# A change to a kernel

A Trainium2 kernel in Tile. Each change is traced through the code before it is run; then its result is given, and at the end why.

## The inputs

From the reference program:

~~~python
D_MODEL = 1024
BATCH = 1
SEQ = 1024
DEPTH = 1
CTX_LEN = 256
GRID_W = 64
MLA_HEADS = 8
NOPE_DIM = 64
ROPE_DIM = 32
V_DIM = 64
QK_DIM = NOPE_DIM + ROPE_DIM
Q_LORA = 256
KV_LORA = 128
MLA_WIDTH = MLA_HEADS * V_DIM
F_GROUPS = 4
F_GROUP_DIM = 128
F_WIDTH = F_GROUPS * F_GROUP_DIM
D_MIX = MLA_WIDTH + F_WIDTH
IN_SPLITS = (Q_LORA, KV_LORA, ROPE_DIM, MLA_WIDTH, F_WIDTH, F_WIDTH)
D_IN = sum(IN_SPLITS)
ROPE_BASE = 10000.0
Q_BLOCK = 128
LN_EPS = 1e-6
DEEPNORM_ALPHA = (2.0 * DEPTH) ** 0.25
DEEPNORM_BETA = (8.0 * DEPTH) ** -0.25
kernel_name = "hybrid_mla_fnet_prefix_block"
_drawn_inputs = setup_inputs
def setup_inputs(seed: int = 0) -> dict:
    key = jax.random.key(seed)
    ks = jax.random.split(key, 20)
    f32 = jnp.float32
    nrm = lambda k, shape, s: jax.random.normal(k, shape, f32) * s
    return {
        "x": nrm(ks[0], (BATCH, SEQ, D_MODEL), 1.0),
        "c": nrm(ks[1], (BATCH, D_MODEL), 1.0),
        "ctx": nrm(ks[2], (BATCH, CTX_LEN, D_MODEL), 1.0),
        "c_ctx": nrm(ks[3], (D_MODEL,), 1.0),
        "w_ada": nrm(ks[4], (DEPTH, D_MODEL, 3 * D_MODEL), 0.5 * D_MODEL ** -0.5),
        "b_ada": nrm(ks[5], (DEPTH, 3 * D_MODEL), 0.02),
        "w_in": nrm(ks[6], (DEPTH, D_MODEL, D_IN), D_MODEL ** -0.5),
        "b_in": nrm(ks[7], (DEPTH, D_IN), 0.02),
        "q_norm_g": 1.0 + nrm(ks[8], (DEPTH, Q_LORA), 0.02),
        "w_q_up": nrm(ks[9], (DEPTH, Q_LORA, MLA_HEADS * QK_DIM), Q_LORA ** -0.5),
        "kv_norm_g": 1.0 + nrm(ks[10], (DEPTH, KV_LORA), 0.02),
        "w_kv_up": nrm(ks[11], (DEPTH, KV_LORA, MLA_HEADS * (NOPE_DIM + V_DIM)), KV_LORA ** -0.5),
        "w_fourier": nrm(ks[12], (DEPTH, F_WIDTH, F_WIDTH), F_WIDTH ** -0.5),
        "b_fourier": nrm(ks[13], (DEPTH, F_WIDTH), 0.02),
        "w_out": nrm(ks[14], (DEPTH, D_MIX, D_MODEL), DEEPNORM_BETA * D_MIX ** -0.5),
        "b_out": nrm(ks[15], (DEPTH, D_MODEL), 0.02),
        "post_ln_g": 1.0 + nrm(ks[16], (DEPTH, D_MODEL), 0.02),
        "post_ln_b": nrm(ks[17], (DEPTH, D_MODEL), 0.02),
    }
def setup_inputs(seed=0):
    import zlib
    import numpy as np
    out = dict(_drawn_inputs(seed))
    spreads = {}
    factors = {'ctx': 8.0,
     'c_ctx': 8.0,
     'b_ada': 8.0,
     'b_in': 8.0,
     'q_norm_g': 8.0,
     'w_q_up': 8.0,
     'kv_norm_g': 8.0,
     'w_kv_up': 3.114,
     'b_fourier': 64.0,
     'b_out': 22.193,
     'post_ln_g': 7.963,
     'post_ln_b': 8.226}
    for name, (base, spread) in spreads.items():
        noise = np.random.default_rng([zlib.crc32(name.encode()), seed]).standard_normal(out[name].shape)
        drawn = base * np.exp(spread * noise) if base else spread * noise
        out[name] = __import__('jax').numpy.asarray(drawn.astype(out[name].dtype))
    for name, factor in factors.items():
        out[name] = (out[name] * factor).astype(out[name].dtype)
    return out
~~~

## The kernel

This version passes the check below. Parts that the changes do not touch are left out, as marked.

~~~python
import math
from contextlib import ExitStack
import numpy as np
import concourse.bass as bass
import concourse.tile as tile
from concourse import mybir
from concourse.masks import make_identity
from concourse._compat import with_exitstack
F32 = mybir.dt.float32
F32R = mybir.dt.float32r
F16 = mybir.dt.float16
I32 = mybir.dt.int32
AF = mybir.ActivationFunctionType
ALU = mybir.AluOpType
AX = mybir.AxisListType
ET = mybir.EngineType
PSUM = bass.MemoryType.PSUM
P = 128
D = 1024
T = 1024
TC = 256
HEADS = 8
QK = 96
EPS = 1e-6
ALPHA = 2.0 ** 0.25
SCALE = 1.0 / math.sqrt(QK)
# ... lines 27 to 34 stand in the diff
LO_CUTS = (((0, 1280, 'p'),), ((0, 1280, 'p'),))
# ... lines 36 to 50 stand in the diff
BP = False
BQ = {"0": False, "1": True, "v": "v"}['0']
BV = False
BACC = {'dynamic_dma_scratch_size': int('1024')}
LIFT = 15.0 * math.log(2.0)
@with_exitstack
def tile_hybrid_block(ctx: ExitStack, tc: tile.TileContext, a, out, dbg=None):
    nc = tc.nc
    const = ctx.enter_context(tc.tile_pool(name="const", bufs=1))
    big = ctx.enter_context(tc.tile_pool(name="big", bufs=NU4))
    small = ctx.enter_context(tc.tile_pool(name="small", bufs=2))
    def u4(shape, dt, name):
        return big.tile(shape, dt, tag="u4", name=name)
    def u5(shape, dt, name):
        return pools["e"].tile(shape, dt, tag="E", name=name, bufs=EB)
    pools = {}
    def tr(name):
        return pools["tr"].tile([P, 512], F32, tag="tr", name=name)
    def split(hi, lo, src, eng=None):
        nc.gpsimd.tensor_scalar(out=hi, in0=src, scalar1=1.0, scalar2=0.0, op0=ALU.mult, op1=ALU.add)
        (eng or nc.vector).tensor_tensor(out=lo, in0=src, in1=hi.bitcast(F32), op=ALU.subtract)
    rest = []
    def hi_v(hi, lo, src):
        nc.vector.tensor_scalar(out=hi, in0=src, scalar1=1.0, scalar2=0.0, op0=ALU.mult, op1=ALU.add)
        rest.append((hi, lo, src))
    def lo_v():
        hi, lo, src = rest.pop()
        nc.vector.tensor_tensor(out=lo, in0=src, in1=hi.bitcast(F32), op=ALU.subtract)
    def value(hi):
        return hi.bitcast(F32) if hi.dtype == F32R else hi
    def split_ps(hi, lo, ps, scale=None):
        if scale is None:
            nc.scalar.activation(out=hi, in_=ps, func=AF.Copy)
            nc.vector.tensor_tensor(out=lo, in0=ps, in1=value(hi), op=ALU.subtract)
        else:
            nc.scalar.activation(out=hi, in_=ps, func=AF.Copy, scale=scale)
            nc.vector.scalar_tensor_tensor(out=lo, in0=ps, scalar=scale, in1=value(hi),
                                           op0=ALU.mult, op1=ALU.subtract)
    def rsqrt(y, v, n):
        hv = small.tile([P, n], F32, tag="rs_v", name="rs_v")
        t = small.tile([P, n], F32, tag="rs_t", name="rs_t")
        nc.scalar.activation(out=t, in_=v, func=AF.Sqrt, bias=eps)
        nc.vector.tensor_scalar(out=hv, in0=v, scalar1=EPS, scalar2=-0.5, op0=ALU.add, op1=ALU.mult)
        nc.vector.reciprocal(out=y, in_=t)
        if n == 1:
            nc.vector.scalar_tensor_tensor(out=t, in0=y, scalar=hv, in1=y, op0=ALU.mult, op1=ALU.mult)
        else:
            nc.vector.tensor_tensor(out=t, in0=y, in1=y, op=ALU.mult)
            nc.vector.tensor_tensor(out=t, in0=t, in1=hv, op=ALU.mult)
        nc.vector.scalar_tensor_tensor(out=y, in0=t, scalar=1.5, in1=y, op0=ALU.add, op1=ALU.mult)
# ... lines 101 to 105 left out
    def dump(name, ap):
        if dbg is not None and name in dbg:
            nc.sync.dma_start(out=dbg[name], in_=ap)
    def mm3(ps, pairs, start=True):
        n = len(pairs)
        for i, (sh, sl, mh, ml) in enumerate(pairs):
            nc.tensor.matmul(ps, lhsT=sh, rhs=mh, start=(start and i == 0), stop=False)
            nc.tensor.matmul(ps, lhsT=sh, rhs=ml, start=False, stop=False)
            nc.tensor.matmul(ps, lhsT=sl, rhs=mh, start=False, stop=(i == n - 1))
# ... lines 115 to 121 left out
    ident = const.tile([P, P], F32, name="ident")
    make_identity(nc, ident)
    sel4 = const.tile([P, 4], F32, name="sel4")
    nc.vector.tensor_tensor(out=sel4[:, 0:2], in0=ident[:, 0:2], in1=ident[:, 32:34], op=ALU.add)
    nc.vector.tensor_tensor(out=sel4[:, 2:4], in0=ident[:, 64:66], in1=ident[:, 96:98], op=ALU.add)
    tr_ctx, ps_ctx, start_ctx = ExitStack(), ExitStack(), ExitStack()
    pools["tr"] = tr_ctx.enter_context(tc.tile_pool(name="ps_tr", bufs=3, space=PSUM, reuse_waits="tile"))
    pools["mm"] = ps_ctx.enter_context(tc.tile_pool(name="ps_mm", bufs=5, space=PSUM, reuse_waits="tile"))
    init = start_ctx.enter_context(tc.tile_pool(name="init", bufs=int("18"), reuse_waits="tile"))
    sc32 = init.tile([P, 8, 32], F32, tag="sc32", name="sc32", bufs=1)
    nc.vector.memset(sc32, 0.0)
    nc.scalar.activation(out=sc32[:, :, 0:2], in_=cc.rearrange("p (k t) -> p k t", t=2), func=AF.Silu)
    def i4(shape, name):
        return init.tile(shape, F32, tag="i4", name=name)
    def mm(name):
        return pools["mm"].tile([P, 512], F32, tag="mm", name=name)
    x_t = [None] * 8
    def load_x(t):
        x_t[t] = i4([P, D], f"x{t}")
        nc.sync.dma_start(out=x_t[t], in_=a["x"][t * P:(t + 1) * P, :])
    w_in = a["w_in"].rearrange("(k p) c -> p k c", p=P)
    class WBlock:
        def __init__(self, col, late=False):
            self.late, self.col, self.hi, self.lo, self.raw = late, col, [None] * 8, [None] * 8, [None] * 2
# ... lines 146 to 148 left out
        def load_half(self, kh):
            raw = i4([P, 4, 256], f"wr{self.col}_{kh}") if self.late else u4([P, 4, 256], F32, f"wr{self.col}_{kh}")
            nc.sync.dma_start(out=raw, in_=w_in[:, 4 * kh:4 * kh + 4, self.col:self.col + 256])
            self.raw[kh] = raw
        def split(self, kh, act=False, k0=0, k1=4):
            if k0 == 0:
                self.parts = (u4([P, 4, 256], F32R, f"wh{self.col}_{kh}"),
                              u4([P, 4, 256], F32R, f"wl{self.col}_{kh}"))
            hi, lo = self.parts
            (split_ps if act else split)(hi[:, k0:k1], lo[:, k0:k1], self.raw[kh][:, k0:k1])
            for k in range(k0, k1):
                self.hi[4 * kh + k] = hi[:, k, :]
                self.lo[4 * kh + k] = lo[:, k, :]
    class WPack:
        def __init__(self, col):
            self.col, self.raw = col, {}
            self.blocks = [WBlock(col + 256 * b) for b in range(3)]
        def load(self, kh, i):
            raw = self.raw[kh, i] = u4([P, 4, 256], F32, f"wr{kh}{i}")
            for k in range(4):
                b0, b1 = max(0, 4 * i - 3 * k), min(3, 4 * i + 4 - 3 * k)
                if b0 < b1:
                    p0 = 3 * k + b0 - 4 * i
                    nc.sync.dma_start(out=raw[:, p0:p0 + b1 - b0, :].rearrange("p b c -> p (b c)"),
                                      in_=w_in[:, 4 * kh + k, self.col + 256 * b0:self.col + 256 * b1])
        def split(self, kh, i, how=None, p0=0, p1=4):
            if p0 == 0:
                self.parts = (u4([P, 4, 256], F32R, f"wh{kh}{i}"), u4([P, 4, 256], F32R, f"wl{kh}{i}"))
            hi, lo = self.parts
            (how or split)(hi[:, p0:p1], lo[:, p0:p1], self.raw[kh, i][:, p0:p1])
            for p in range(p0, p1):
                k, b = divmod(4 * i + p, 3)
                self.blocks[b].hi[4 * kh + k] = hi[:, p, :]
                self.blocks[b].lo[4 * kh + k] = lo[:, p, :]
    mod = const.tile([P, 8, 4], F32, name="mod")
    w_mod = a["w_ada"].rearrange("(k p) (s c) -> p k s c", p=P, s=3)
    GROUPS = [(i,) for i in range(8)]
    ada, ada_ps, ada_rows = {}, {}, {}
    def load_group(g):
# ... lines 188 to 190 left out
        for k0 in range(0, 8, kk):
            w = i4([P, kk, 2, n], f"wada{g}_{k0}")
            for j in range(2):
                nc.sync.dma_start(out=w[:, :, j], in_=w_mod[:, k0:k0 + kk, j, c0:c0 + n])
            for i in range(kk):
                ada[g, k0 + i] = w[:, i]
    def ada_mms(g):
        n = P * len(GROUPS[g])
        ps = ada_ps[g] = tr(f"ada{g}")
# ... lines 200 to 204 left out
        row = small.tile([P, 256], F32, tag="h", name="row", bufs=4)
        nc.scalar.activation(out=row[:, 0:n], in_=ps[:, 0:n], func=AF.Copy)
        ada_rows[g] = row
    def ada_out(g):
        row, pt, m = ada_rows[g], ada_ps[g][:, 256:264], len(GROUPS[g])
        for i in range(m):
            nc.tensor.matmul(pt[:, 4 * i:4 * i + 4], lhsT=row[:, i * P:(i + 1) * P], rhs=sel4, start=True, stop=True)
        pv = pt[:, 0:4 * m].rearrange("p (i j) -> p i j", j=4)
        d0 = GROUPS[g][0]
        dts = slice(d0, d0 + m)
        nc.vector.tensor_tensor(out=mod[:, dts, 0:2], in0=pv[:, :, 0:2],
                                in1=bada[:, d0:d0 + m].unsqueeze(2).to_broadcast([P, m, 2]), op=ALU.add)
        nc.vector.scalar_tensor_tensor(out=mod[:, dts, 2:4], in0=pv[:, :, 2:4], scalar=1.0,
                                       in1=bada[:, 8 + d0:8 + d0 + m].unsqueeze(2).to_broadcast([P, m, 2]),
                                       op0=ALU.add, op1=ALU.add)
# ... lines 220 to 238 left out
    def modulate(tiles, dt, which, hi, lo):
        n = len(tiles) * P
        pt = tr(f"h{which}_{dt}")
# ... lines 242 to 252 left out
    def fm_mms(ps, w, m, half, ks, parts=range(3)):
        cs = slice(m * P, (m + 1) * P)
# ... lines 255 to 260 left out
    def x_tr(half, dt, ts=range(4)):
        if ts[0] == 0:
            xps[half, dt] = tr(f"x{half}_{dt}")
        pt = xps[half, dt]
        for t in ts:
            nc.tensor.transpose(pt[:, t * P:(t + 1) * P], x_t[4 * half + t][:, dt * P:(dt + 1) * P], ident)
    def x_out(half, dt):
        if (half, dt // 2) not in xnT:
            shape, name = [P, 2, 512], f"xnT{half}{dt // 2}"
# ... lines 270 to 291 left out
    def fin(half, dt, gs, parts=range(3)):
# ... lines 293 to 298 left out
    def fin_out(half, g):
        ps, hs, bias = fps[g, half], slice(512 * half, 512 * half + 512), bfm[:, 4 + g:5 + g]
# ... lines 301 to 436 left out
    def load_wt():
        for k2 in range(4):
            raw = i4([P, 2, 416], f"wtr{k2}")
            nc.sync.dma_start(out=raw, in_=w_in[:, 2 * k2:2 * k2 + 2, 0:416])
            wtr.append(raw)
    for b in range(1, 4):
# ... lines 443 to 450 left out
        else:
            for k2 in range(4):
                hi = u4([P, 2, 416], F32R, f"wth{k2}")
                lo = u4([P, 2, 416], F32R, f"wtl{k2}")
# ... lines 455 to 504 left out
    def normalise(t0, t1):
# ... lines 506 to 515 left out
        for t in range(t0, t1, 2):
            src, dst = psb[t // 2][:, :, 384:416], kr[:, t:t + 2, 64:96]
# ... lines 518 to 521 left out
    def latents_t(hf):
        cs = slice(512 * hf, 512 * hf + 512)
        for kt in range(2):
            pt = tr(f"qt{kt}{hf}")
# ... lines 526 to 528 left out
        pt = tr(f"ckt{hf}")
# ... lines 530 to 540 left out
    for kt in range(2):
        raw = u4([P, 768], F32, f"wqr{kt}")
        nc.sync.dma_start(out=raw, in_=a["w_q_up"][kt * P:(kt + 1) * P, :])
        hi = u4([P, 768], F32R, f"wqh{kt}")
        lo = u4([P, 768], F32R, f"wql{kt}")
# ... lines 546 to 585 left out
    def q_mms(t, hg):
        sl = slice(t * P, (t + 1) * P)
        ps = mm(f"qup{t}{hg}")
        cs = slice(384 * hg, 384 * hg + 384)
# ... lines 590 to 598 left out
    with tc.manual_schedule(engines={ET.PE}):
# ... lines 600 to 604 left out
        pt = tr("cktc")
# ... lines 606 to 610 left out
        pools["e"] = mid_ctx.enter_context(tc.tile_pool(name="epool", bufs=2, reuse_waits="tile"))
        qpool = mid_ctx.enter_context(tc.tile_pool(name="qpool", bufs=2, reuse_waits="tile"))
        q_sb = [qpool.tile([P, 4, 8, QK], F32, tag="q", name=f"q_sb{i}") for i in range(2)]
        def tables(nm, NK):
            tabs = []
            for ty in range(2):
                raw = u4([P, 4, NK], F32, f"{nm}r{ty}")
                nc.sync.dma_start(out=raw, in_=a[nm][ty])
                hi, lo = u4([P, 4, NK], F32R, f"{nm}h{ty}"), u4([P, 4, NK], F32R, f"{nm}l{ty}")
# ... lines 620 to 650 left out
    def evac(hi, lo, ps, pool, scale=None):
# ... lines 652 to 670 left out
    def build_kt(pair, c, pool):
        ms = slice(pair * P, (pair + 1) * P)
        n = 512 if c < 2 else 256
        pt = tr(f"kt{pair}{c}")
        src = ((ck_hi[:, 512 * c:512 * c + 512], ck_lo[:, 512 * c:512 * c + 512]) if c < 2
               else (ckc[:, 0, :], ckc[:, 1, :]))
        mm3(pt[:, 0:n], [(wk[:, 0, ms], wk[:, 1, ms], *src)])
        for e in range(2):
            s = (2 * pair + e) % NSET
            if c < 2:
                hi, lo = KTh[s][0:64, 512 * c:512 * c + 512], KTl[s][0:64, 512 * c:512 * c + 512]
            else:
                hi, lo = KTc[s][0:64, 0, :], KTc[s][0:64, 1, :]
            evac(hi, lo, pt[64 * e:64 * e + 64, 0:n], pool)
    V = {}
    def build_v(grp, i2, pool):
        if grp == 0 and i2 % 2 == 0:
            V[grp, i2 // 2] = u4([P, 2, 2, 4, 2, 64], F16, f"V{grp}{i2}")
        elif i2 == 0:
# ... lines 690 to 692 left out
        pt = tr(f"v{grp}{i2}")
        for i in range(2):
            mm3(pt[:, 256 * i:256 * i + 256],
# ... lines 696 to 698 left out
        evac(vt[:, :, 0, :], vt[:, :, 1, :], pt.rearrange("p (a c) -> p a c", c=64), pool)
    QTs = {}
    def build_qt(h, half, pool):
        pt = tr(f"qh{h}{half}")
        for i in range(4):
            nc.tensor.transpose(pt[0:QK, i * P:(i + 1) * P], q_sb[h // 4][:, h % 4, 4 * half + i, :], ident)
        QT = u4([P, 2, 512], F32R, f"QT{h}{half}")
        evac(QT[0:QK, 0, :], QT[0:QK, 1, :], pt[0:QK, :], pool, -SCALE)
        QTs[h, half] = QT
    NSET = 3
    KTh, KTl, KTc = [], [], []
    def key_rope():
        for s in range(NSET):
            KTh.append(u4([P, T], F32R, f"KTh{s}"))
            KTl.append(u4([P, T], F32R, f"KTl{s}"))
            if s == 0:
                c0 = u4([P, 2, 2, TC], F32R, "KTc0")
        KTc.extend([c0[:, 0], c0[:, 1], ckc_k1[:, 1]])
        for hf in range(3):
            n = 4 if hf < 2 else 2
            pt = tr(f"krt{hf}")
            for i in range(n):
                nc.tensor.transpose(pt[0:96, i * P:(i + 1) * P], kr[:, 4 * hf + i, :], ident)
            if hf < 2:
                cs = slice(512 * hf, 512 * hf + 512)
                split_ps(KTh[0][64:96, cs], KTl[0][64:96, cs], pt[64:96, :])
            else:
                split_ps(KTc[0][64:96, 0, :], KTc[0][64:96, 1, :], pt[64:96, 0:256])
    def key_rope_copy(s):
        for dst, src in ((KTh[s], KTh[0]), (KTl[s], KTl[0]), (KTc[s], KTc[0])):
            nc.sync.dma_start(out=dst[64:96].bitcast(F32), in_=src[64:96].bitcast(F32))
    mixf = gf
    pqs = []
    for par in range(2):
        pq = []
        for nt in range(4):
# ... lines 735 to 740 left out
            else:
                if nt % 2 == 0:
                    t2 = pools["e"].tile([P, 2, 2, 2, 4, 64], F32R, tag="ET", name=f"pqs{par}{nt}", bufs=ETB)
                t = t2[:, nt % 2]
            pv = ps.rearrange("p (g t c) -> p t g c", t=2, c=64)
            split_ps(t[:, :, 0], t[:, :, 1], pv)
# ... lines 747 to 749 left out
    nyq = pools["e"].tile([72, 2, 258], F32R, tag="EH", name="nyq", bufs=EHB)
    nc.gpsimd.memset(nyq.bitcast(F32), 0.0)
    wn = pools["e"].tile([72, 2, 512], F32R, tag="EH", name="wn", bufs=EHB)
    for rows, to in ((slice(0, 64), 0), (slice(64, 72), 1)):
        nc.gpsimd.tensor_scalar(out=wn[rows, to], in0=wnr[rows], scalar1=1.0, scalar2=0.0, op0=ALU.mult, op1=ALU.add)
    nc.vector.tensor_tensor(out=wn[64:72, 0], in0=wnr[64:72], in1=wn[64:72, 1].bitcast(F32), op=ALU.subtract)
# ... lines 756 to 761 left out
    for par, NK in enumerate((258, 256)):
# ... lines 763 to 766 left out
        if par == 1:
            tabs.append(tables("to", NK))
# ... lines 769 to 771 left out
        else:
            both = pools["e"].tile([P, 2, 2, 2, NK], F32R, tag="ET", name="ABT1", bufs=ETB)
            AT, BT = both[:, 0], both[:, 1]
        NT_ = nyq[:, par]
        for ty, dst in ((0, AT), (1, BT)):
            tab = tabs[par][ty]
            for gp in range(2):
                ps = mm(f"pd{par}{ty}{gp}")
                cs = slice(P * gp, P * gp + P)
                mm3(ps[:, 0:NK], [(pq[nt][:, ty, 0, cs], pq[nt][:, ty, 1, cs], *tab[nt]) for nt in range(4)])
                split_ps(dst[:, gp, 0, :], dst[:, gp, 1, :], ps[:, 0:NK])
            if ty == 0:
                ps = mm(f"pn{par}")
                for nt in range(4):
                    rows = pq[nt].rearrange("p t h c -> p (t h c)")[:, 512:1024:64]
                    for hl in range(2):
                        nc.tensor.matmul(ps[0:8, 0:NK], lhsT=rows, rhs=tab[nt][hl], start=(nt == 0 and hl == 0),
                                         stop=(nt == 3 and hl == 1))
                for r in (0, 64):
                    nc.scalar.activation(out=NT_[r:r + 8, 0:NK], in_=ps[0:8, 0:NK], func=AF.Copy)
                nc.vector.tensor_tensor(out=NT_[32:40, 0:NK], in0=ps[0:8, 0:NK], in1=value(NT_[0:8, 0:NK]), op=ALU.subtract)
        four.append((AT, BT, NT_))
        if par == 0:
            wsq = small.tile([P, 512], F32R, tag="h", name="wsq", bufs=4)
            nc.scalar.activation(out=wsq, in_=wkr[:, 1, :], func=AF.Square, scale=kg)
            ones = small.tile([P, P], F32R, tag="h", name="ones", bufs=4)
# ... lines 798 to 804 left out
            nc.vector.tensor_scalar(out=vp, in0=vp, scalar1=1e-18, scalar2=2.0 ** -10, op0=ALU.max, op1=ALU.mult)
            nc.vector.tensor_single_scalar(out=vp.bitcast(I32), in_=vp.bitcast(I32), scalar=0x7F800000, op=ALU.bitwise_and)
            nc.vector.reciprocal(out=vscale[:, 1], in_=vp)
        if par == 1:
            vrow = mm("vrow")
            dg = small.tile([P, 512], F32R, tag="h", name="dg", bufs=4)
            for b in range(4):
                nc.vector.tensor_scalar_mul(dg[:, b * P:(b + 1) * P], ident, vscale[:, 1, b:b + 1])
            nc.tensor.matmul(vrow, lhsT=ones, rhs=dg, start=True, stop=True)
            nc.vector.tensor_tensor(out=wkr[:, 1, :], in0=wkr[:, 1, :], in1=vrow, op=ALU.mult)
            split(wv[:, 0, :], wv[:, 1, :], wkr[:, 1, :])
    def fourier_out(par, m, alloc):
        AT, BT, NT_ = four[par]
        NK = (258, 256)[par]
        ms = slice(m * P, (m + 1) * P)
        pa, pb = alloc(f"pa{par}{m}"), alloc(f"pb{par}{m}")
        nc.tensor.matmul(pa[:, 0:NK], lhsT=wn[:, 0, ms], rhs=NT_[:, 0:NK], start=True, stop=False)
        mm3(pa[:, 0:NK], [(wp_hi[:, gp, ms], wp_lo[:, gp, ms], AT[:, gp, 0, :], AT[:, gp, 1, :])
                          for gp in range(2)], False)
        mm3(pb[:, 0:NK], [(wm_hi[:, gp, ms], wm_lo[:, gp, ms], BT[:, gp, 0, :], BT[:, gp, 1, :])
                          for gp in range(2)])
        ta = small.tile([P, 512], F32, tag="h", name="ta", bufs=4)
        nc.scalar.activation(out=ta[:, 0:NK], in_=pa[:, 0:NK], func=AF.Identity, bias=bfo[:, m:m + 1])
        mf = mixf[m]
        if par == 0:
            outs = ((slice(0, 513, 2), 0, 257, ALU.subtract), (slice(1022, 512, -2), 1, 256, ALU.add))
        else:
            outs = ((slice(1, 512, 2), 0, 256, ALU.subtract), (slice(1023, 512, -2), 0, 256, ALU.add))
        for ks, r0, r1, op in outs:
            tf = small.tile([P, 512], F32, tag="h", name="tf", bufs=4)
            nc.vector.tensor_tensor(out=tf[:, r0:r1], in0=ta[:, r0:r1], in1=pb[:, r0:r1], op=op)
            nc.gpsimd.tensor_tensor(out=mf[:, ks], in0=tf[:, r0:r1], in1=mf[:, ks], op=ALU.mult)
        return ta
    if KR == 0:
        first_keys()
    for par, NK in enumerate((258, 256)):
        for m in range(4 if par == 0 else 2):
            ta = fourier_out(par, m, mm)
# ... lines 843 to 851 stand in the diff
            self.grp, self.e = self.h // 4, self.h % 2
# ... lines 853 to 858 stand in the diff
            return QT[0:QK, 0, qs], QT[0:QK, 1, qs]
        def s_lat(self, j, c):
# ... lines 861 to 875 stand in the diff
                nc.scalar.activation(out=self.mx[:, j:j + 1], in_=self.mx[:, 2 + j:3 + j], func=AF.Identity, bias=lift)
            else:
                {"v": nc.vector, "p": nc.gpsimd}[BIA].tensor_scalar(out=self.mx[:, j:j + 1], in0=self.mx[:, 2 + j:3 + j], scalar1=LIFT, scalar2=0.0,
                                    op0=ALU.add, op1=ALU.add)
        def exp(self, j):
            qt = 2 * self.pr + j
            nc.scalar.activation(out=self.E[j], in_=self.E[j], func=AF.Exp, scale=-1.0, bias=self.mx[:, j:j + 1],
                                 accum_out=sums[self.h][:, qt:qt + 1])
        def hi(self, j):
            self.EH[j] = pools["e"].tile([P, 2, 1280], F16, tag="EH", name="EH", bufs=EHB)
            for c0, c1, eng in (HI_LAST if self.n >= NLAST else HI_CUTS)[j]:
                o, i = self.EH[j][:, 0, c0:c1], self.E[j][:, c0:c1]
                if eng == "a":
                    nc.scalar.activation(out=o, in_=i, func=AF.Copy)
                else:
                    {"v": nc.vector, "p": nc.gpsimd}[eng].tensor_scalar(out=o, in0=i, scalar1=1.0, scalar2=0.0,
                                                                        op0=ALU.mult, op1=ALU.add)
        def lo(self, j):
            for c0, c1, eng in (LO_LAST if self.n >= NLAST else LO_CUTS)[j]:
# ... lines 895 to 903 stand in the diff
            po = self.po[:, 0:256]
            tiles = self.ET.rearrange("p j t q -> p (j t) q")
# ... lines 906 to 912 stand in the diff
                    else:
                        g = kt % 2
                        nc.tensor.matmul(po[64 * g:64 * g + 64], lhsT=v[:, 0], rhs=e, start=False,
                                         stop=(kt >= 8), tile_position=(0, 64 * g))
        def pv_top(self):
            mine, other = self.rows()
            self.pvt = small.tile([P, 512], F32, tag="h", name="pvt", bufs=4)
            nc.scalar.activation(out=self.pvt[mine, 0:256], in_=self.po[other, 0:256], func=AF.Copy)
            if RP:
                nc.scalar.activation(out=self.pvt[mine, 256:512], in_=self.po[mine, 0:256], func=AF.Copy)
        def rows(self):
            e = self.e
            return slice(64 * e, 64 * e + 64), slice(64 - 64 * e, 128 - 64 * e)
        def pv_out(self):
            mine, other = self.rows()
            (nc.gpsimd if RP else nc.vector).tensor_tensor(
                out=ats[self.h // 2][mine, 256 * self.pr:256 * self.pr + 256],
                in0=self.pvt[mine, 256:512] if RP else self.po[mine, 0:256], in1=self.pvt[mine, 0:256], op=ALU.add)
    ats, sums, rinv, rbs = {}, {}, {}, {}
    def sum_rows(h):
        rinv[h] = small.tile([P, 8], F32, tag="ri", name="ri", bufs=3)
        nc.vector.reciprocal(out=rinv[h], in_=sums[h])
    def finish_rows(pair, half):
        rb = small.tile([P, 4, 2, 64], F32, tag="h", name="rb", bufs=4)
        for e in range(2):
            o, i = rb[:, :, e, :], rinv[2 * pair + e][:, 4 * half:4 * half + 4].unsqueeze(2).to_broadcast([P, 4, 64])
            if RBE == "a":
                nc.scalar.activation(out=o, in_=i, func=AF.Copy)
            else:
                nc.gpsimd.tensor_scalar(out=o, in0=i, scalar1=1.0, scalar2=0.0, op0=ALU.mult, op1=ALU.add)
        rbs[pair, half] = rb
    def finish_pair(pair, half):
        hs = slice(512 * half, 512 * half + 512)
        rb = rbs[pair, half]
        pt = tr(f"r{pair}{half}")
        for i in range(4):
            nc.tensor.transpose(pt[:, i * P:(i + 1) * P], rb[:, i].rearrange("p a b -> p (a b)"), ident)
        def out():
            nc.vector.scalar_tensor_tensor(out=gm[pair][:, hs], in0=pt, scalar=vscale[:, 0, pair:pair + 1],
                                           in1=gm[pair][:, hs], op0=ALU.mult, op1=ALU.mult)
            {'v': nc.vector, 'p': nc.gpsimd}[GME].tensor_tensor(out=gm[pair][:, hs], in0=ats[pair][:, hs], in1=gm[pair][:, hs], op=ALU.mult)
        on_dve(out)
    ORDER = [4, 5, 6, 7, 0, 1, 2, 3]
    wo, mix, gate = {}, {}, []
    def gate_rows():
        g = u4([P, D], F32, "gate")
# ... lines 959 to 977 stand in the diff
        kt = ORDER[i]
        mh, ml = mix[kt][0][:, sl], mix[kt][1][:, sl]
        wh, wl = wo[kt]
        for st, w in ((mh, wh), (mh, wl), (ml, wh)):
            for c in cuts:
                nc.tensor.matmul(ps[c], lhsT=st, rhs=w[:, c[0]:c[1]], start=(i == 0 and st is mh and w is wh),
# ... lines 984 to 993 stand in the diff
    for h in range(HEADS - 1):
        if h % 2:
            for c in range(3):
                fills[4 * h + FT['k'][c]].append(lambda c=c, p=(h + 1) // 2: build_kt(p, c, BP))
        for hf in range(2):
            fills[4 * h + FT['q'][hf]].append(lambda hf=hf, h1=h + 1: build_qt(h1, hf, BQ))
        if h % 2:
            p = h // 2
            fills[4 * h + FT['r']].append(lambda p=p: (finish_rows(p, 0), finish_rows(p, 1)))
            for hf in range(2):
                fills[4 * h + FT['p'][hf]].append(lambda hf=hf, p=p: finish_pair(p, hf))
    for i, n in enumerate(FT['v']):
        fills[n].append(lambda i=i: build_v(1, i, BV))
    fills[FT['g']].append(gate_rows)
    pairs = {n: Pair(n) for n in range(NP)}
    def start_head(h):
        if h % 2 == 0:
# ... lines 1011 to 1018 stand in the diff
    warm = small.tile([P, 1], F32, tag="warm", name="warm")
    nc.scalar.activation(out=warm, in_=ta[:, 0:1], func=AF.Exp, scale=0.0)
    p0 = pairs[0]
    with tc.manual_schedule(engines={ET.PE}):
        VA, VB = eval('(1,3)')
        for i2 in range(VA):
            build_v(0, i2, False)
        p0.s_lat(0, 0)
        p0.s_lat(0, 1)
# ... lines 1028 to 1036 stand in the diff
            p0.lo(0)
        p0.s_lat(1, 0)
        p0.s_lat(1, 1)
# ... lines 1040 to 1048 stand in the diff
            p0.lo(1)
        for m in range(2, 4):
            fourier_out(1, m, tr)
    for m in range(4):
        dump(f"mixf{m}", mixf[m])
    with tc.manual_schedule(engines={{'P': ET.PE, 'V': ET.DVE, 'A': ET.Activation, 'G': ET.Pool, 'S': ET.SP}[c] for c in MAN}):
        for n in range(NP + LAG):
            nxt, prv = pairs.get(n + 1), pairs.get(n - LAG)
# ... lines 1057 to 1069 stand in the diff
                if op[-1] == "'":
# ... lines 1071 to 1077 stand in the diff
                        if len(op) == 2 or op[2] == "abc"[hf]:
                            who.s_lat(k, hf)
                elif c == "m":
                    who.max_lat(k)
                elif c == "t":
                    who.bias(k)
                elif c == "x":
                    who.exp(k)
                elif op == "ga" or op == "gv":
                    for ab in ("a" if op == "ga" else "av"):
# ... lines 1088 to 1093 stand in the diff
                    who.lo(k)
                elif c == "P":
                    lst = PVL[int(op[1])]
                    who.pv(lst, first=lst[0] == 0, last=lst[-1] == 9)
                elif c == "R":
                    who.pv_out() if op == "Rv" else who.pv_top()
                elif c == "f":
                    if fill:
                        late["on"] = n > 0
                        fill.pop(0)()
                        late["on"] = False
                elif c == "s":
# ... lines 1106 to 1114 stand in the diff
            while fill:
                fill.pop(0)()
            for ab in "av":
# ... lines 1118 to 1124 stand in the diff
                sum_rows(HEADS - 1)
                for hf in range(2):
                    finish_rows(HEADS // 2 - 1, hf)
                    finish_pair(HEADS // 2 - 1, hf)
    for m in range(4):
        dump(f"mixa{m}", gm[m])
    mid_ctx.close()
    tail = ctx.enter_context(tc.tile_pool(name="tail", bufs=8, reuse_waits="tile"))
    def tl(name):
# ... lines 1134 to 1141 stand in the diff
    nc.gpsimd.tensor_tensor(out=bo, in0=bo, in1=gate[0], op=ALU.mult)
    lng = tl("lng")
    nc.sync.dma_start(out=lng, in_=a["post_ln_g"].to_broadcast([P, D]))
    lnb = tl("lnb")
    nc.sync.dma_start(out=lnb, in_=a["post_ln_b"].to_broadcast([P, D]))
    def finish(t, ps):
        sl = slice(t * P, (t + 1) * P)
        xr = tl(f"xr{t}")
        nc.sync.dma_start(out=xr, in_=a["x"][sl, :])
        nc.vector.scalar_tensor_tensor(out=xr, in0=xr, scalar=ALPHA, in1=bo, op0=ALU.mult, op1=ALU.add)
        st = small.tile([P, 3, 6], F32, tag="bnf", name="bnf")
        for j, c in enumerate(ps):
            cs = slice(*c)
            nc.vector.tensor_tensor(out=xr[:, cs], in0=ps[c], in1=xr[:, cs], op=ALU.add)
            nc.vector.bn_stats(out=st[:, j, :], in_=xr[:, cs])
        mv = small.tile([P, 2], F32, tag="mvf", name="mvf")
        nc.vector.bn_aggr(out=mv, in_=st[:, 0:len(ps), :])
        rs = small.tile([P, 1], F32, tag="rsf", name="rsf")
        if t == 7:
            nm = small.tile([P, 1], F32, tag="nmf", name="nmf")
            nc.vector.tensor_scalar(out=nm, in0=mv[:, 0:1], scalar1=-1.0, scalar2=0.0, op0=ALU.mult, op1=ALU.add)
        rsqrt(rs, mv[:, 1:2], 1)
        for c in ps:
            cs = slice(*c)
            if t == 7 and c[0] >= 512:
                nc.scalar.activation(out=xr[:, cs], in_=xr[:, cs], func=AF.Identity, bias=nm)
                nc.gpsimd.tensor_tensor(out=xr[:, cs], in0=xr[:, cs], in1=lng[:, cs], op=ALU.mult)
                continue
            nc.vector.scalar_tensor_tensor(out=xr[:, cs], in0=xr[:, cs], scalar=mv[:, 0:1], in1=lng[:, cs],
                                           op0=ALU.subtract, op1=ALU.mult)
        for c in ps:
            cs = slice(*c)
            nc.vector.scalar_tensor_tensor(out=xr[:, cs], in0=xr[:, cs], scalar=rs, in1=lnb[:, cs],
                                           op0=ALU.mult, op1=ALU.add)
            nc.sync.dma_start(out=out[sl, cs], in_=xr[:, cs])
    for t in range(3):
        if t not in pss:
# ... lines 1179 to 1185 stand in the diff
    for t in range(3, 7):
        ps = po_t(t)
        for i in range(8):
# ... lines 1189 to 1195 stand in the diff
    finish(7, ps)
    at_ctx.close()
def _constants():
    n = np.arange(512, dtype=np.float64)
    s = 1.0 / math.sqrt(1024 * 128)
    c = np.arange(128)[:, None]
    j = np.arange(64)[None, :]
    ct = np.cos(2 * np.pi * ((c * j) % 128) / 128) * s
    ct[:, 0] *= 0.5
    st = np.sin(2 * np.pi * ((c * j) % 128) / 128) * s
    st[:, 0] = np.where(np.arange(128) % 2 == 0, 1.0, -1.0) * s
    dft = np.concatenate([ct, st], 1).astype(np.float32)
    def tab(k):
        ang = 2 * np.pi * ((n[:, None] * k[None, :]) % 1024) / 1024
        t = np.stack([np.cos(ang), np.sin(ang)])
        return np.ascontiguousarray(t.reshape(2, 4, 128, -1).transpose(0, 2, 1, 3)).astype(np.float32)
    to = tab(2.0 * np.arange(256) + 1)
# ... lines 1213 to 1217 left out
    cs = np.cos(ang.astype(np.float64))
    sn = np.sin(ang.astype(np.float64))
    lay = lambda t: np.ascontiguousarray(t.reshape(8, 128, 32).transpose(1, 0, 2)).astype(np.float32)
    return {"dft": dft, "to": to, "te": te, "rcos": lay(np.concatenate([cs, cs], 1)),
            "rsin": lay(np.concatenate([-sn, sn], 1))}
def _layout(inputs):
# ... lines 1224 to 1228 left out
    d = {
        "x": i["x"][0], "ctx": i["ctx"][0],
        "cols": np.concatenate([
            np.stack([i["c"][0].reshape(8, 128).T, i["c_ctx"].reshape(8, 128).T], 2).reshape(128, 16),
            i["b_ada"][0, 0:2048].reshape(16, 128).T, b_in[416:1952].reshape(12, 128).T,
            i["q_norm_g"][0].reshape(2, 128).T, i["kv_norm_g"][0].reshape(128, 1),
            i["b_fourier"][0].reshape(4, 128).T], 1),
# ... lines 1236 to 1240 left out
        "w_out": i["w_out"][0], "b_out": i["b_out"], "post_ln_g": i["post_ln_g"], "post_ln_b": i["post_ln_b"],
# ... lines 1242 to 1244 left out
def kernel(**inputs):
# ... lines 1246 to 1250 left out
    for name, v in arrays.items():
        feed[f"in_{name}_dram"] = v
        aps[name] = nc.dram_tensor(f"in_{name}_dram", v.shape, mybir.dt.from_np(v.dtype), kind="ExternalInput").ap()
# ... lines 1254 to 1258 left out
~~~

## The check

Each version is built for the chip and then run in the instruction-level simulator with its race detector on. The run must end, and the outputs must be finite and agree with the reference within bounds. A version can fail by a data race, a semaphore race, a deadlock, NaN or inf, wrong values, a read of memory that it has not written, or a refusal by the build. The simulator fills memory that was never written with NaN and refuses most reads of bytes that still belong to an earlier tile. Tile gives a tile its slot at its first write; tiles of one tag take their slots in the order in which the code first writes them, while other ready work may be reordered; a deadlock over slots is found when the kernel is built. The race detector takes semaphore waits and drains, with what follows from them, as order. Queue order serves between TensorE's matmuls and transposes, except in the row-tile case below; on another engine it does not order a compute instruction's write after an earlier compute instruction's read, whatever the distance. It also counts as data races, when nothing orders them, two engines on one PSUM bank and 32-partition quadrant, reads included; two matmuls from different row tiles of one tiling mode into one bank and quadrant; and two Pool instructions in which different Q7 cores both read or both write the same 16 partitions, the cores being counted from each operand's start partition. A wait on an engine's compute instruction covers its earlier compute instructions. Most reads of SBUF or PSUM bytes last written under another tensor's name are refused, padding included.

## Change 1, to the kernel above

~~~diff
--- before.py
+++ after.py
@@ -27,8 +27,10 @@
 NU4 = int('30')
 PVT = '1' == '1'
 RP = '0' == '1'
-MAN = 'P'
-SEQ = "ga S0 h1' l1' f P0 P1 ga Ra Rv m0 t0 s x0 s h0 l0 S1b S1c E0 E3 gv S1a m1 t1 f gv E2 x1 E1".split()
+MAN = 'PVAGS'
+ON_PE = set()
+KCUT = ((0, 1, 2, 3), (4, 5, 6, 7), (8, 9))
+SEQ = "gv S0a S0c S0b x1' f m0 ga h1' P0 S1b P1 S1a S1c t0 x0 Ra gv m1 f l1' t1 Rv h0 l0 ga s s".split()
 PVL = eval('[[0,1,2,3,4],[5,6,7,8,9]]')
 TABP = eval('(("to", 0),)')
 HI_CUTS = (((0, 1280, 'a'),), ((0, 1280, 'a'),))
@@ -36,15 +38,15 @@
 RBE = 'p'
 GME = 'p'
 BIA = 'v'
-SEQ2 = "S0c S0a h1' E1 l1' P0 S0b S1c P1 ga Ra Rv m0 t0 x0 h0 s s l0 ga S1b E0 E3 f gv S1a m1 t1 f gv E2 x1".split() or SEQ
+SEQ2 = "gv S0a S0c S0b x1' f m0 ga h1' E P0 S1b P1 E E S1a S1c t0 x0 Ra gv m1 f l1' t1 s Rv h0 l0 ga s s s".split()
 NSEQ2 = int('30')
 NLAST = int('28')
 HI_LAST = HI_CUTS
 LO_LAST = LO_CUTS
-LATE = eval('(30, 31, 32, 33)')
+INSIDE = (((4, 18, 20), (5, 22, 23), (6, 26, 26), (7, 28, 29)), ((0, 30, 31), (1, 31, 32)))
 NHI = int('8')
 EB = int('3')
-FT = eval("{'k': [0, 0, 1], 'q': [1, 2], 'r': 4, 'p': [5, 5], 'v': [14, 14, 15, 15, 15], 'g': 22, 's': [24, 27]}")
+FT = eval("{'k': [0, 0, 1], 'q': [1, 2], 'r': 4, 'p': [5, 5], 'v': [11, 14, 15, 16, 17], 'g': 18}")
 ETB = int('3')
 LAG = int('2')
 EHB = int('3')
@@ -843,9 +845,9 @@
     ps_ctx.close()
     tr_ctx.close()
     at_ctx = ExitStack()
-    pools["tr"] = at_ctx.enter_context(tc.tile_pool(name="ps_tr2", bufs=2, space=PSUM, reuse_waits="tile"))
+    pools["tr"] = at_ctx.enter_context(tc.tile_pool(name="ps_tr2", bufs=3, space=PSUM, reuse_waits="tile"))
     ps_s = at_ctx.enter_context(tc.tile_pool(name="ps_s", bufs=1, space=PSUM, reuse_waits="tile"))
-    SS = [ps_s.tile([P, 1536], F32, tag=f"SS{j}", name=f"SS{j}") for j in range(2)]
+    SA = ps_s.tile([P, 2560], F32, tag="SS", name="SS")
     class Pair:
         def __init__(self, n):
             self.n, self.h, self.pr = n, n // 4, n % 4
@@ -853,6 +855,7 @@
             self.E, self.EH, self.ET = [None, None], [None, None], None
             self.mx = None
             self.po = None
+            self.pt = {}
         def q(self, j):
             QT = QTs[self.h, self.pr // 2]
             qs = slice(((2 * self.pr + j) % 4) * P, ((2 * self.pr + j) % 4) * P + P)
@@ -861,15 +864,15 @@
             s = self.h % NSET
             if c < 2:
                 cs = slice(512 * c, 512 * c + 512)
-                k, o = (KTh[s][0:QK, cs], KTl[s][0:QK, cs]), 512 * c
+                k, o = (KTh[s][0:QK, cs], KTl[s][0:QK, cs]), 1536 * j + 512 * c
             else:
-                k, o = (KTc[s][0:QK, 0, :], KTc[s][0:QK, 1, :]), 1024
-            mm3(SS[j][:, o:o + k[0].shape[-1]], [(*self.q(j), *k)])
+                k, o = (KTc[s][0:QK, 0, :], KTc[s][0:QK, 1, :]), 1024 + 256 * j
+            mm3(SA[:, o:o + k[0].shape[-1]], [(*self.q(j), *k)])
         def max_lat(self, j):
             if j == 0:
                 self.mx = small.tile([P, 4], F32, tag="mx", name="mx")
             self.E[j] = u5([P, 1280], F32, "E")
-            nc.vector.tensor_scalar(out=self.E[j], in0=SS[j][:, 0:1280], scalar1=0.0, scalar2=3e38,
+            nc.vector.tensor_scalar(out=self.E[j], in0=SA[:, 1280 * j:1280 * j + 1280], scalar1=0.0, scalar2=3e38,
                                     op0=ALU.add, op1=ALU.min, accum_out=self.mx[:, 2 + j:3 + j])
         def bias(self, j):
             if BIA == "a":
@@ -895,9 +898,27 @@
                 cs = slice(c0, c1)
                 {"v": nc.vector, "p": nc.gpsimd}[eng].tensor_tensor(
                     out=self.EH[j][:, 1, cs], in0=self.E[j][:, cs], in1=self.EH[j][:, 0, cs], op=ALU.subtract)
-            if j == 0:
+            self.weights_t()
+            nc.sync.dma_start(out=self.ET[:, j], in_=self.EH[j].rearrange("p l k -> p (l k)"), transpose=True)
+        def weights_t(self):
+            if self.ET is None:
                 self.ET = pools["e"].tile([P, 2, 20, P], F16, tag="ET", name="ET", bufs=ETB)
-            nc.sync.dma_start(out=self.ET[:, j], in_=self.EH[j].rearrange("p l k -> p (l k)"), transpose=True)
+        def on_pe(self, j):
+            return (self.n, j) in ON_PE
+        def e_tr(self, j, c):
+            self.weights_t()
+            kts = KCUT[c]
+            pt = self.pt[j, c] = tr("et")
+            for i, kt in enumerate(kts):
+                nc.tensor.transpose(pt[:, i * P:(i + 1) * P], self.E[j][:, kt * P:(kt + 1) * P], ident)
+        def e_out(self, j, c, what="av"):
+            k0, n = KCUT[c][0], len(KCUT[c])
+            pt = self.pt[j, c][:, 0:n * P].rearrange("p (k q) -> p k q", q=P)
+            hi, lo = self.ET[:, j, k0:k0 + n], self.ET[:, j, 10 + k0:10 + k0 + n]
+            if "a" in what:
+                nc.scalar.activation(out=hi, in_=pt, func=AF.Copy)
+            if "v" in what:
+                nc.vector.tensor_tensor(out=lo, in0=pt, in1=hi, op=ALU.subtract)
         def pv(self, kts, first=False, last=False):
             if first:
                 self.po = tr("pv")
@@ -906,7 +927,7 @@
             for hl in range(2):
                 for kt in kts:
                     v = V[self.grp, kt // 4][:, kt // 2 % 2, kt % 2, self.h % 4]
-                    t, d = 10 * hl + kt, 20
+                    t, d = 10 * hl + kt, 20 + (kt + 2) % 10 - kt
                     e = tiles[:, t:t + d + 1:d, :]
                     if hl == 0:
                         nc.tensor.matmul(po, lhsT=v.rearrange("p l c -> p (l c)"), rhs=e, start=(kt == 0), stop=False)
@@ -959,19 +980,24 @@
         for j in range(2):
             nc.sync.dma_start(out=g[:, 512 * j:512 * j + 512], in_=gsum[j:j + 1, :].to_broadcast([P, 512]))
         gate.append(g)
-    def prep(kt, alloc=None, n=1, parts=None):
-        raw = alloc(f"wor{kt}") if alloc else u4([P, D], F32, f"wor{kt}")
-        nc.sync.dma_start(out=raw, in_=a["w_out"][kt * P:(kt + 1) * P, :])
-        part = parts or (lambda name: u4([P, D], F32R, name))
-        wo[kt] = (part(f"woh{kt}"), part(f"wol{kt}"))
-        mix[kt] = (part(f"mh{kt}"), part(f"ml{kt}"))
+    raws = {}
+    def load_wo(kt, alloc=None):
+        raws[kt] = alloc(f"wor{kt}") if alloc else u4([P, D], F32, f"wor{kt}")
+        nc.sync.dma_start(out=raws[kt], in_=a["w_out"][kt * P:(kt + 1) * P, :])
+    def prep(kt, n=2, part=None, how=None):
+        part = part or (lambda name: u4([P, D], F32R, name))
+        how = how or split
         src = mixf[kt - 4] if kt >= 4 else gm[kt]
         cs = [slice(D // n * i, D // n * (i + 1)) for i in range(n)]
         def gated(c):
-            nc.vector.tensor_tensor(out=raw[:, c], in0=raw[:, c], in1=gate[0][:, c], op=ALU.mult)
+            nc.vector.tensor_tensor(out=raws[kt][:, c], in0=raws[kt][:, c], in1=gate[0][:, c], op=ALU.mult)
+        def parts(to, name, c, x):
+            if kt not in to:
+                to[kt] = (part(f"{name}h{kt}"), part(f"{name}l{kt}"))
+            how(to[kt][0][:, c], to[kt][1][:, c], x[:, c])
         return ([lambda c=c: gated(c) for c in cs]
-                + [lambda c=c: split(wo[kt][0][:, c], wo[kt][1][:, c], raw[:, c]) for c in cs]
-                + [lambda c=c: split(mix[kt][0][:, c], mix[kt][1][:, c], src[:, c]) for c in cs])
+                + [lambda c=c: parts(wo, "wo", c, raws[kt]) for c in cs]
+                + [lambda c=c: parts(mix, "m", c, src) for c in cs])
     HALVES = ((0, 512), (512, 1024))
     def out_mms(ps, t, i, cuts=HALVES):
         sl = slice(t * P, (t + 1) * P)
@@ -984,10 +1010,11 @@
                                  stop=(i == 7 and st is ml))
     def po_t(t):
         if t % 4 < 2:
-            return {c: SS[t % 4][:, c[0]:c[1]] for c in HALVES}
+            o = 1536 * (t % 4)
+            return {c: SA[:, o + c[0]:o + c[1]] for c in HALVES}
         if t % 4 == 2:
             return {c: tr(f"o{t}{c[0]}") for c in HALVES}
-        return {c: SS[c[0] // 512][:, 1024:1536] for c in HALVES}
+        return {HALVES[0]: SA[:, 1024:1536], HALVES[1]: tr(f"o{t}")}
     NP = 4 * HEADS
     fills = {n: [] for n in range(NP + LAG)}
     fills[0] = [lambda: build_qt(0, 1, False)] + [lambda i2=i2: build_v(0, i2, False) for i2 in range(3, 5)]
@@ -1011,8 +1038,8 @@
             ats[h // 2] = u4([P, T], F32, f"at{h}")
         sums[h] = small.tile([P, 8], F32, tag="sums", name="sums")
     steps, pss = [], {}
-    early = {(0, 0): (0, 0), (0, 1): (0, 1), (1, 0): (1, 0), (1, 1): (1, 1)}
-    done = {}
+    early = [(t, i) for i in range(len(INSIDE[0])) for t in range(2)]
+    done = set()
     start_head(0)
     key_rope_copy(1)
     key_rope_copy(2)
@@ -1028,9 +1055,12 @@
         p0.s_lat(0, 2)
         for i2 in range(VA, VB):
             build_v(0, i2, False)
-        p0.max_lat(0)
-        p0.bias(0)
-        p0.exp(0)
+        if "m0'" not in SEQ:
+            p0.max_lat(0)
+        if "t0'" not in SEQ:
+            p0.bias(0)
+        if "x0'" not in SEQ:
+            p0.exp(0)
         if "h0'" not in SEQ:
             p0.hi(0)
         if "l0'" not in SEQ:
@@ -1040,9 +1070,12 @@
         p0.s_lat(1, 2)
         for i2 in range(VB, 3):
             build_v(0, i2, False)
-        p0.max_lat(1)
-        p0.bias(1)
-        p0.exp(1)
+        if "m1'" not in SEQ:
+            p0.max_lat(1)
+        if "t1'" not in SEQ:
+            p0.bias(1)
+        if "x1'" not in SEQ:
+            p0.exp(1)
         if "h1'" not in SEQ:
             p0.hi(1)
         if "l1'" not in SEQ:
@@ -1057,13 +1090,13 @@
             h = n // 4
             if nxt is not None and (n + 1) % 4 == 0:
                 start_head((n + 1) // 4)
-            if n % 4 == 3 and n < NP - 1:
-                sum_rows(n // 4)
             fill = fills[n]
-            if n in FT['s']:
-                steps += prep(4 + FT['s'].index(n), n=2)
-            if n in LATE:
-                steps += prep(ORDER[2 + LATE.index(n)])
+            for kt, r, _ in INSIDE[0] + INSIDE[1]:
+                if n == r:
+                    load_wo(kt)
+            for kt, _, r in INSIDE[0] + INSIDE[1]:
+                if n == r:
+                    steps += prep(kt, how=split_ps if n >= NP - 2 else None)
             for op in (SEQ2 if n >= NSEQ2 else SEQ):
                 k = int(op[1]) if len(op) > 1 and op[1].isdigit() else 0
                 who, c = nxt, op[0]
@@ -1071,7 +1104,9 @@
                     who = pairs.get(n)
                 if c in "PR":
                     who = prv
-                if c in "SCmtxhlPR" and who is None:
+                if c in "SCmtxhlPRTU" and who is None:
+                    continue
+                if c in "hlTU" and who.on_pe(k) != (c in "TU"):
                     continue
                 if c == "S":
                     for hf in range(3):
@@ -1088,6 +1123,10 @@
                         for f in late[ab]:
                             f()
                         late[ab].clear()
+                elif c == "T":
+                    who.e_tr(k, "abc".index(op[2]))
+                elif c == "U":
+                    who.e_out(k, "abc".index(op[2]))
                 elif c == "h":
                     who.hi(k)
                 elif c == "l":
@@ -1106,9 +1145,9 @@
                     if steps:
                         steps.pop(0)()
                 elif c == "E":
-                    if (n - NP + 1, k) in early:
-                        done[n] = done.get(n, -1) + 1
-                        t, i = early[n - NP + 1, done[n]]
+                    if n >= NP - 1 and early:
+                        t, i = early.pop(0)
+                        done.add((t, i))
                         if t not in pss:
                             pss[t] = po_t(t)
                         out_mms(pss[t], t, i)
@@ -1118,7 +1157,9 @@
                 for f in late[ab]:
                     f()
                 late[ab].clear()
-            if n == NP - 1 or n == NP + LAG - 1:
+            if n % 4 == 3 and n < NP - 1:
+                sum_rows(n // 4)
+            if n == NP + LAG - 1:
                 while steps:
                     steps.pop(0)()
             if n == NP + LAG - 1:
@@ -1134,8 +1175,9 @@
         return tail.tile([P, D], F32, tag="tl", name=name)
     def tw(name):
         return tail.tile([P, D], F32R, tag="tw", name=name)
-    for kt in ORDER[2 + len(LATE):]:
-        for step in prep(kt, tl, parts=tw if kt in ORDER[-2:] else None):
+    for kt in ORDER[sum(map(len, INSIDE)):]:
+        load_wo(kt, tl)
+        for step in prep(kt, 1, tw, split_ps):
             step()
     bo = tl("bo")
     nc.sync.dma_start(out=bo, in_=a["b_out"].to_broadcast([P, D]))
@@ -1179,7 +1221,7 @@
             pss[t] = po_t(t)
     for i in range(8):
         for t in range(3):
-            if (t, i) not in early.values():
+            if (t, i) not in done:
                 out_mms(pss[t], t, i)
     for t in range(3):
         finish(t, pss[t])
@@ -1189,7 +1231,7 @@
             out_mms(ps, t, i)
         finish(t, ps)
     ps = dict(zip(((0, 512), (512, 768), (768, 1024)),
-                  (tr("o70"), SS[1][:, 1024:1280], SS[0][:, 0:256])))
+                  (tr("o70"), SA[:, 1024:1280], SA[:, 0:256])))
     for c in ps:
         for i in range(8):
             out_mms(ps, 7, i, (c,))
~~~

### Trace

1. The diff, in order.
- Constants: `MAN` becomes all five engines; `SEQ` and `SEQ2` are reordered, with x1 becoming `x1'`; `INSIDE` replaces `LATE`; 'v' fills move to 11, 14..17 and 'g' to 18; `ON_PE` is empty.
- PSUM: tag tr goes from 2 to 3 bufs; `SS0`, `SS1` become one `SA` [P, 2560].
- `s_lat` and `max_lat` get new columns; `lo` takes ET through `weights_t`; `e_tr` and `e_out` are new; `pv` gets a new step d.
- `load_wo` and `prep` are separated, `split_ps` being possible.
- `po_t` and the last `ps` move to SA and tr; `early` is a list, `done` a set.
- The prologue gains guards; `sum_rows` moves to the end of n; the drain of `steps` runs only at n=33.

2. PSUM space. SA is 2560*4 = 10240 bytes, five banks; tr takes three. That makes 8 of 8 banks.

3. Columns of SA. j=0: c0 at 0, c1 at 512, c2 at 1024..1279. j=1: c0 at 1536, c1 at 2048..2559, c2 at 1024+256 = 1280..1535. `max_lat(0)` reads 0:1280 and `max_lat(1)` reads 1280:2560. Each read is fully written by its own three calls. No matmul output crosses a bank.

4. Bank 2 (1024..1535) now carries both context parts. Does the `start` of S1c destroy S0c's sum? The Trainium skill's PSUM page says that the first-matmul flag clears bits over the bank, not data. Each `mm3` group is complete (three matmuls) before the next one in that bank, so only bits go.

5. Can PE write bank 2 while DVE reads it? In n, S1c comes after `m0` in the code and shares bank 2 with it; next trip S0c shares it with `m1`. SA is one tile, and Tile orders two engines on the same bank of one tensor even at disjoint columns. `m0` beside S1b (bank 4) and S1a (bank 3) touches different banks.

6. Key order. E[1] is now [tiles 8, 9, 0..7], so key tile kt sits at (kt+2)%10. `d = 20 + (kt + 2) % 10 - kt`, second index t+d = 10*hl+20+(kt+2)%10. kt=0, hl=0: 0 and 22. kt=7, hl=1: 17 and 39, stop 40, of 40 tiles. kt=8: d=12, 8 and 20. kt=9, hl=1: 19 and 31. All match V's kt. Row sums and maxima do not depend on order.

7. First section. `x1'`, `h1'`, `l1'` are in SEQ, so exp(1), hi(1), lo(1) are skipped and run at n=0 on pair 0. m0, t0, x0, h0, l0, m1, t1 run here. Each happens once.

8. Order inside n. `x1'` reads mx of pair n before `m0` of pair n+1 writes a new one. `h1'` follows `x1'`, and `l1'` follows `h1'`. For the primed `l1'`, `ET` exists from `l0` one trip earlier. PV of pair n-2 needs its ET[:,1], whose DMA was issued at trip n-2.

9. Slots, with every engine in code order: does any first write need a release that comes later?
- E (3): at `m1` the live ones are E1 of pair n, E0 and E1 of n+1, exactly 3; `l1'` then releases one.
- ET (3): `l0` at n makes pair n+1 beside n and n-1; n-2 was read at P0, P1 earlier.
- EH (3): nyq and wn leave one slot for p0.hi(0); `h1'` at n=0 follows their last readers.
- tr (3): f, then po, gv empties the first, f again, Rv releases po; extra fills run with `late` off. At n=17 there are four fills: the last two evacuate at once, with one pending.
- tag h (4): two rb and one pvt.
- mx, sums (2): each old one is read before the second next is written.

10. `sum_rows(h)` at the end of n=4h+3 follows `x1'` of pair 4h+3 in that same trip. `finish_rows` sits at 4h+4. `rinv` has three slots, and the pair's two are read at n=8p+8, before a fourth is written.

11. V group 1. build_v(1, i) runs at 11, 14, 15, 16, 17; its first pv is pair 16 at n=18. The allocation for i2=0 is left out. q_sb[0] is last read by build_qt(3, 1) at n=10, so 11 is past that too. Nothing printed makes n=11 tighter than n=14.

12. Gate and weights. gate_rows at 18, gated from 20. Each prep has six steps. SEQ has two s: kt4 in 20-22, kt5 in 23-25, kt6 in 26-28, kt7 in 29, ending at 30 where SEQ2 has four. kt0: four at 31, two at 32. kt1: two at 32, four at 33. gm[0] and gm[1] are finished at 9 and 17. Loads at 18, 22, 26, 28, 30, 31 are never later than the prep.

13. u4 tag, 30 slots, from printed names. Around n=17: K tiles 7, ckc_k1 1, gm 4, mixf 4, V 3, QT 3, at 1, ck 2, wk and wv 2, about 27. At n=18 V and wv go, gate and wor4 come: 25. At n=21, with wo4: about 26. At n=22 ck and wk are gone, m4 and wor5 have come: about 26. At n=28 to 30: about 28 at most, since key set 2 is free after n=22 and set 0 after n=26. At n=31 keys and QT are gone. Some hidden names may sit in this tag; the printed ones fit.

14. E steps. `early` has 8 entries; n=31, 32, 33 pop 3, 3, 2. They use ORDER 4..7, ready at n=30. t=0 writes banks 0, 1, t=1 banks 3, 4; the last `max_lat` of pair 31 is at n=30, and S is skipped at 31 because `nxt` is None. The groups stay open with nothing else in those banks. `(t, i) not in done` issues the remaining i = 4..7 for t=0 and 1, including the stop.

15. Tail. ORDER[6:] = [2, 3], 8 tw tiles of 8; `load_wo` precedes `prep`. t=2 takes two tr, t=3 one tr and bank 2. t=7: one tr, bank 2, bank 0; its bank 0 write after finish(4)'s read is a same-tile dependence.

16. Legality. `split_ps` on SBUF sources uses ScalarE copy and VectorE subtract, both legal there; GpSimd touches no PSUM. `hlTU` with an empty ON_PE lets h and l run, and `e_tr`, `e_out` are never called. No name of `SS`, `LATE` or FT['s'] remains in the printed code.

17. Weighing. No fault is found. The riskiest access is S1c into bank 2 while `m0` may still read it; the single tile `SA` with bank-level dependences closes it. The leftover risk is slot room under five fixed engine orders, in particular hidden u4 users. A pass is expected.

Verdict before the run: it passes the check (chance of passing: 80 in 100).

### Result

The version passed the check.

## Why change 1 passed

A near version produced NaN or inf:

~~~text
NonfiniteError: ri_3043 has 8192 nonfinite elements, 25%
~~~

From that version to this one:

~~~diff
--- before.py
+++ after.py
@@ -1056,7 +1056,10 @@
         for i2 in range(VA, VB):
             build_v(0, i2, False)
-        p0.max_lat(0)
-        p0.bias(0)
-        p0.exp(0)
+        if "m0'" not in SEQ:
+            p0.max_lat(0)
+        if "t0'" not in SEQ:
+            p0.bias(0)
+        if "x0'" not in SEQ:
+            p0.exp(0)
         if "h0'" not in SEQ:
             p0.hi(0)
@@ -1068,7 +1071,10 @@
         for i2 in range(VB, 3):
             build_v(0, i2, False)
-        p0.max_lat(1)
-        p0.bias(1)
-        p0.exp(1)
+        if "m1'" not in SEQ:
+            p0.max_lat(1)
+        if "t1'" not in SEQ:
+            p0.bias(1)
+        if "x1'" not in SEQ:
+            p0.exp(1)
         if "h1'" not in SEQ:
             p0.hi(1)
~~~

Moving the second exponential is where this most easily breaks. `SEQ` now holds `x1'`, so the main loop calls `who.exp(1)` for pair n itself, pair 0 included at n=0. The prologue also handles pair 0. The line `if "x1'" not in SEQ:` leaves `p0.exp(1)` out there, so `E[1]` of pair 0 is exponentiated once.

The near version calls `p0.exp(1)` unguarded and the loop calls it again. `exp` works in place: `out=self.E[j], in_=self.E[j]`, scale -1, same `mx`. The first pass leaves weights up to about e^LIFT = 32768. The second computes exp(mx - weight) from those, no longer from scores, and rewrites the sum through `accum_out`. Likely `mx` is far below zero in all 128 rows, so the sum underflows to 0 and `nc.vector.reciprocal(out=rinv[h], in_=sums[h])` gives inf. The message names `ri`, that tile's name. The count fits the read in `finish_rows`, which broadcasts four columns of `rinv` to [P, 4, 64], 32768 elements. One column of the four is 128 * 64 = 8192 elements, 25%, and pair 0 with j=1 has exactly one column, `qt` = 1. So that column is nonfinite in every row.

The other guards (`m0'`, `t0'`, `x0'`, `m1'`, `t1'`) change nothing, since `SEQ` holds none of those words. The deciding rule, one application of an in-place exponential, comes from the code.

On a chip. No chip run of this version is shown, and a pass in the simulator leaves that open.

The trace in hindsight. The forecast was right. Step 7 decided it: exp(1) is skipped in the prologue, runs at n=0, "Each happens once". Steps 3, 6, 12 and 14 recount correctly. Step 17 ranked S1c against `m0` in bank 2 as riskiest, while the near version fell to the doubled exponential. Step 13 gave approximate slot counts and rested partly on hidden u4 names; step 11 left the left-out allocation open. The pass settles both for the build and simulator.

To carry over. When an in-place step such as `exp` moves from a prologue into a loop that also handles the first item, check that the prologue call is dropped for that item, so that it runs exactly once.
